# A change to a kernel

A Trainium2 kernel in Tile. Each change is traced through the code before it is run; then its result is given, and at the end why.

## The inputs

From the reference program:

~~~python
D_MODEL = 1024
BATCH = 1
SEQ = 1024
DEPTH = 1
DEC_BATCH = 1
DEC_SEQ = 32
PAST_LEN = 512
CHUNK = 64
HEAD_DIM = 64
ATT_WIDTH = D_MODEL // 2
N_HEADS = ATT_WIDTH // HEAD_DIM
N_KV_HEADS = N_HEADS // 2
GQA_GROUP = N_HEADS // N_KV_HEADS
ROT_DIM = HEAD_DIM // 4
ROPE_THETA = 500000.0
IDX_HEADS = 8
IDX_DIM = 64
TOPK_MAX = 256
RWKV_WIDTH = D_MODEL - ATT_WIDTH
RWKV_HEADS = RWKV_WIDTH // HEAD_DIM
W_LORA = 32
A_LORA = 32
G_LORA = 96
SHIFT_WIDTH = 3 * RWKV_WIDTH + W_LORA + A_LORA + G_LORA
PROJ_WIDTH = N_HEADS * HEAD_DIM + 2 * N_KV_HEADS * HEAD_DIM + IDX_HEADS * IDX_DIM + IDX_DIM + IDX_HEADS + SHIFT_WIDTH
D_FF = 4 * D_MODEL
NORM_EPS = 1e-6
GN_EPS = 64e-5
L2_EPS = 1e-12
kernel_name = 'hybrid_dsa_rwkv7_stream_step'
_drawn_inputs = setup_inputs
def setup_inputs(seed: int = 0) -> dict:
    key = jax.random.key(seed)
    ks = iter(jax.random.split(key, 40))
    def nrm(shape, scale):
        return jax.random.normal(next(ks), shape, jnp.float32) * scale
    L = DEPTH
    return {
        'x_prompt': nrm((BATCH, SEQ, D_MODEL), 1.0),
        'x_sample': nrm((DEC_BATCH, DEC_SEQ, D_MODEL), 1.0),
        'cache_k': nrm((L, DEC_BATCH, PAST_LEN, N_KV_HEADS, HEAD_DIM), 1.0),
        'cache_v': nrm((L, DEC_BATCH, PAST_LEN, N_KV_HEADS, HEAD_DIM), 1.0),
        'cache_kidx': nrm((L, DEC_BATCH, PAST_LEN, IDX_DIM), 1.0),
        'state_wkv': nrm((L, DEC_BATCH, RWKV_HEADS, HEAD_DIM, HEAD_DIM), 0.3),
        'state_shift': nrm((L, DEC_BATCH, 1, SHIFT_WIDTH), 1.0),
        'norm_mix': 1.0 + nrm((L, D_MODEL), 0.02),
        'w_in': nrm((L, D_MODEL, PROJ_WIDTH), D_MODEL ** -0.5),
        'q_gain': 1.0 + nrm((L, HEAD_DIM), 0.02),
        'k_gain': 1.0 + nrm((L, HEAD_DIM), 0.02),
        'kidx_ln_g': 1.0 + nrm((L, IDX_DIM), 0.02),
        'kidx_ln_b': nrm((L, IDX_DIM), 0.02),
        'mu_shift': jax.random.uniform(next(ks), (L, SHIFT_WIDTH), jnp.float32),
        'w0': nrm((L, RWKV_WIDTH), 0.5),
        'w2': nrm((L, W_LORA, RWKV_WIDTH), 0.5 * W_LORA ** -0.5),
        'a0': nrm((L, RWKV_WIDTH), 0.1),
        'a2': nrm((L, A_LORA, RWKV_WIDTH), 0.5 * A_LORA ** -0.5),
        'g2': nrm((L, G_LORA, RWKV_WIDTH), G_LORA ** -0.5),
        'k_k': 0.85 + nrm((L, RWKV_WIDTH), 0.05),
        'k_a': 1.0 + nrm((L, RWKV_WIDTH), 0.05),
        'r_k': nrm((L, RWKV_HEADS, HEAD_DIM), 0.1),
        'ln_x_g': 1.0 + nrm((L, RWKV_WIDTH), 0.02),
        'ln_x_b': nrm((L, RWKV_WIDTH), 0.02),
        'w_out': nrm((L, D_MODEL, D_MODEL), D_MODEL ** -0.5),
        'norm_ffn': 1.0 + nrm((L, D_MODEL), 0.02),
        'w_ff1': nrm((L, D_MODEL, D_FF), D_MODEL ** -0.5),
        'w_ff2': nrm((L, D_FF, D_MODEL), D_FF ** -0.5),
    }
def setup_inputs(seed=0):
    import zlib
    import numpy as np
    out = dict(_drawn_inputs(seed))
    spreads = {}
    factors = {'q_gain': 33.895,
     'kidx_ln_g': 2.737,
     'kidx_ln_b': 3.117,
     'k_k': 25.26,
     'ln_x_g': 7.378,
     'ln_x_b': 7.515,
     'norm_ffn': 3.21}
    for name, (base, spread) in spreads.items():
        noise = np.random.default_rng([zlib.crc32(name.encode()), seed]).standard_normal(out[name].shape)
        drawn = base * np.exp(spread * noise) if base else spread * noise
        out[name] = jnp.asarray(drawn.astype(out[name].dtype))
    for name, factor in factors.items():
        out[name] = (out[name] * factor).astype(out[name].dtype)
    return out
~~~

## The kernel

This version passes the check below. Parts that the changes do not touch are left out, as marked.

~~~python
import numpy as np
T=1056
OUTSHAPES={'y_prompt':(1024,1024),'y_sample':(32,1024),'k_prompt':(1024,256),'v_prompt':(1024,256),'kidx_prompt':(1024,64),
 'wkv_prompt':(8,64,64),'shift_prompt':(1696,),'k_sample':(32,256),'v_sample':(32,256),'kidx_sample':(32,64),'wkv_sample':(8,64,64),'shift_sample':(1696,)}
RAW=['w0','a0','x_prompt','x_sample','cache_k','cache_v','cache_kidx','state_wkv','w_in','w2','a2','g2','w_out','w_ff1','w_ff2']
def rope():
    inv=np.float32(500000.0)**(-np.arange(0,16,2,dtype=np.float32)/np.float32(16))
    pos=np.concatenate([np.arange(1024),512+np.arange(32),np.zeros(96)]).astype(np.float32)
    ang=(pos[:,None]*inv[None,:]).astype(np.float32)
    c=np.cos(ang.astype(np.float64)).astype(np.float32); s=np.sin(ang.astype(np.float64)).astype(np.float32)
    r=np.stack([np.concatenate([c,c],1),np.concatenate([-s,s],1)])
    return np.ascontiguousarray(r.reshape(2,9,128,16).transpose(0,2,1,3))
def gmask():
    s=np.arange(64)
    m=np.zeros((128,128),np.float32)
    m[:64,:64]=s[:,None]<s[None]; m[64:,:64]=m[:64,:64]
    m[:64,64:]=s[:,None]<=s[None]; m[64:,64:]=m[:64,64:]
    return m
def col(v,n=128):
    return np.ascontiguousarray(np.asarray(v).reshape(-1,128).T)
def padc(v):
    o=np.zeros((128,1),np.float32); o[:len(v),0]=v; return o
def shiftcols(v):
    return np.concatenate([padc(v[1536:1600]),padc(v[1600:1696])]+[padc(v[g*512+hp*128:g*512+hp*128+128]) for hp in range(4) for g in range(3)],1)
def pvec(I):
    f=lambda n:I[n][0]
    cols=[col(f('norm_mix')),col(f('norm_ffn')),
          shiftcols(f('mu_shift')),shiftcols(I['state_shift'][0,0,0]),
          col(f('w0')),col(f('a0')),col(f('k_k')),col(f('k_a')),col(f('r_k').reshape(-1)),col(f('ln_x_g')),col(f('ln_x_b'))]
    return np.ascontiguousarray(np.concatenate(cols,1).astype(np.float32))
def pack(I):
    A={n:np.ascontiguousarray(I[n]) for n in RAW}
# ... lines 33 to 39 left out
    A['eye16']=np.tile(np.eye(16,dtype=np.float32).reshape(1,256),(128,1))
# ... lines 41 to 52 left out
AF = mybir.ActivationFunctionType
ALU = mybir.AluOpType
AX = mybir.AxisListType
PSUM = bass.MemoryType.PSUM
DRAM = bass.MemoryType.DRAM
FMAX = 3.4028234663852886e38
BIG = 3.0e38
T = 1056
NT = 9
D = 1024
DEC = -0.5 * float(np.exp(-0.5))
TB = [(0, 352), (352, 352), (704, 352)]
ZB = [(1536, 64), (1600, 96)] + [(g * 512 + hp * 128, 128) for hp in range(4) for g in range(3)]
def rows_of(t):
    return 128 if t < 8 else 32
def keys_of(t):
    return 128 * (t + 1) if t < 8 else 544
class K:
    pass
def runs(o):
    r = []
    for a, n in o:
        if r and r[-1][0] + r[-1][1] == a:
            r[-1] = (r[-1][0], r[-1][1] + n)
        else:
            r.append((a, n))
    return r
def flat(a):
    return a.rearrange("p a b -> p (a b)")
def load_consts(S):
    nc, cp, I = S.nc, S.cp, S.I
    S.ident = cp.tile([128, 128], F32, name="ident")
    S.pv = cp.tile([128, I["pvec"].shape[1]], F32, name="pv")
    S.mhalf = cp.tile([128, 32], F32, name="mhalf")
    nc.gpsimd.memset(S.mhalf, -0.5)
    S.shl = cp.tile([128, 2, 14], F32, name="shl")
def shift_rows(S, rp, ps):
    nc, O = S.nc, S.O
    p = ps.tile([128, 512], F32, name="pr", bufs=PRB)
    nc.tensor.transpose(p[:28, :128], S.shl.rearrange("p a b -> p (a b)"), S.ident)
    so = S.rs.tile([28, 128], F32, name="tmp", bufs=2)
    nc.scalar.copy(so, p[:28, :128])
    for s, o in enumerate((O["shift_prompt"], O["shift_sample"])):
        nc.sync.dma_start(o[0:1536].rearrange("(a b) -> a b", a=12), so[s * 14:s * 14 + 12])
        nc.sync.dma_start(o[1536:1600].rearrange("(a b) -> a b", a=1), so[s * 14 + 12:s * 14 + 13, 0:64])
        nc.sync.dma_start(o[1600:1696].rearrange("(a b) -> a b", a=1), so[s * 14 + 13:s * 14 + 14, 0:96])
def rsqrt_small(S, out, in_, n):
    S.nc.gpsimd.tensor_tensor(out, in_, S.mhalf[:in_.shape[0], :n], op=ALU.pow)
def rms_rows(S, pool, x, xj, gbc, out, r):
    nc = S.nc
    ss = pool.tile([128, 3], F32, name="ss", bufs=2)[:r]
    nc.scalar.activation(xj, x, AF.Square, accum_out=ss[:, 0:1])
    nc.vector.tensor_scalar(ss[:, 1:2], ss[:, 0:1], 1.0 / D, 1e-6, op0=ALU.mult, op1=ALU.add)
    rsqrt_small(S, ss[:, 2:3], ss[:, 1:2], 1)
    nc.vector.scalar_tensor_tensor(out, x, ss[:, 2:3], gbc[:r], op0=ALU.mult, op1=ALU.mult)
def transpose_split(S, ps, tag, xs, hi, lo, t, r):
    nc = S.nc
    for q in range(2):
        pt = ps.tile([128, 4, 128], F32, name=tag, bufs=2)
        for b in range(4):
            f = (q * 4 + b) * 128
            nc.tensor.transpose(pt[:, b, :r], xs[:, f:f + 128], S.ident[:r, :r])
        dst = (slice(None), slice(q * 4, q * 4 + 4), slice(t * 128, t * 128 + r))
        nc.scalar.copy(hi[dst], pt[:, :, :r])
        nc.vector.tensor_tensor(lo[dst], pt[:, :, :r], hi[dst].bitcast(F32), op=ALU.subtract)
def phase_a(S, pwx, pwy, pa, pi, px, xp, ps, late):
    nc, I, O = S.nc, S.I, S.O
    w_in = I["w_in"][0]
    xh = xp.tile([128, 8, T], F32R, name="xh")
    xl = xp.tile([128, 8, T], F32R, name="xl")
    cs = pa.tile([128, NT, 16], F32, name="cs")
    sn = pa.tile([128, NT, 16], F32, name="sn")
    gains = pa.tile([128, 4, 64], F32, name="gains")
    def wprep(tag, o, n, dve=True):
        W = []
        pool, size = {"x": (pwx, 328), "y": (pwy, 512), "z": (late.get("pz"), 128)}[tag]
        for k in range(8):
            raw = pwx.tile([128, 512], F32, name="wraw", bufs=3)
            c = 0
            for a, m in runs(o if isinstance(o, list) else [(o, n)]):
                nc.sync.dma_start(raw[:, c:c + m], w_in[k * 128:(k + 1) * 128, a:a + m])
                c += m
            hi = pool.tile([128, size], F32R, name="wh" + tag, bufs=8)
            lo = pool.tile([128, size], F32R, name="wl" + tag, bufs=8)
            (nc.vector.tensor_copy if dve and k % HIM < HID else nc.scalar.copy)(hi[:, :n], raw[:, :n])
            nc.gpsimd.tensor_tensor(lo[:, :n], raw[:, :n], hi[:, :n].bitcast(F32), op=ALU.subtract)
            W.append((hi, lo))
        return W
    gbc = px.tile([128, D], F32, name="gbc")
    def x_load(t):
        r = rows_of(t)
        x = px.tile([128, D], F32, name="x", bufs=3)[:r]
        nc.sync.dma_start(x, I["x_prompt"][0][t * 128:t * 128 + r] if t < 8 else I["x_sample"][0])
        return x
    def x_tile(t, x):
        r = rows_of(t)
        rms_rows(S, px, x, junk2[:r], gbc, x, r)
        transpose_split(S, ps, "pt", x, xh, xl, t, r)
        if t == 8:
            for i, y in enumerate((xh, xl)):
                nc.gpsimd.tensor_copy(S.xs[:, :, 32 * i:32 * i + 32], y[:, :, 1024:T])
    def proj_tok(z, t, W, n):
        r = rows_of(t)
        acc = ps.tile([128, 512], F32, name="acc", bufs=ACB)
# ... lines 157 to 172 left out
    def rope(z, t, H):
        r = z.shape[0]
        t1 = pa.tile([128, 12, 16], F32, name="rt1", bufs=2)[:r, :H]
        t2 = pa.tile([128, 12, 16], F32, name="rt2", bufs=2)[:r, :H]
        c = cs[:r, t][:, None, :].to_broadcast([r, H, 16])
        s0 = sn[:r, t, 0:8][:, None, :].to_broadcast([r, H, 8])
        s1 = sn[:r, t, 8:16][:, None, :].to_broadcast([r, H, 8])
        nc.gpsimd.tensor_tensor(t1, z[:, :, 0:16], c, op=ALU.mult)
        nc.gpsimd.tensor_tensor(t2[:, :, 0:8], z[:, :, 8:16], s0, op=ALU.mult)
        nc.gpsimd.tensor_tensor(t2[:, :, 8:16], z[:, :, 0:8], s1, op=ALU.mult)
        nc.gpsimd.tensor_tensor(z[:, :, 0:16], t1, t2, op=ALU.add)
    iw = pa.tile([128, NT, 8], F32, name="iw")
    G = S.tk.tile([128, 4096], F32, name="G")
    S.sc, c = {}, 0
    for t in range(4, NT):
        n = 664 if t == 8 else 128 * (t + 1)
        S.sc[t] = G[:, c:c + n]
        c += n
    for t in (2, 3):
        S.sc[t] = S.tk.tile([128, 128 * (t + 1)], F32, name="AR", bufs=4)
    TK = []
    for SL in SLS:
        X = K()
        TK.append(X)
        X.SL, X.exact = SL, SL is SLS[0]
        for a, d in (("cnt", F32), ("nac", I32), ("cnd", I32), ("cns", F32), ("need", F32)):
            setattr(X, a, S.tk.tile([128, len(SL)], d, name=a + str(len(SL))))
        X.off = S.tk.tile([128, 2, len(SL)], F32, name="off" + str(len(SL)))
    ones = S.tk.tile([128, 1], F32, name="ones")
    nc.gpsimd.memset(ones, 1.0)
    junk, junk2 = [S.tk.tile([128, 1024], BF16, name="AR", bufs=4) for _ in range(2)]
    kiA = pi.tile([128, 1024], F32R, name="kiA")
    kiB = pi.tile([128, 1024], F32R, name="kiB")
    ksA = pi.tile([128, 544], F32R, name="ksA")
    ksB = pi.tile([128, 544], F32R, name="ksB")
    KN = {}
    def key_T(A, B, col, src, r):
        pt = ps.tile([128, 512], F32, name="pt", bufs=2)
        nc.tensor.transpose(pt[:, :r], flat(src), S.ident[:r, :r])
        nc.scalar.copy(A[:, col:col + r], pt[:, :r])
        nc.vector.tensor_tensor(B[:, col:col + r], pt[:, :r], A[:, col:col + r].bitcast(F32), op=ALU.subtract)
    def key_tile(t, W):
        r = rows_of(t)
        z = pa.tile([128, 328], F32, name="za", bufs=2)[:r]
# ... lines 217 to 219 left out
        st = pa.tile([128, 8], F32, name="st", bufs=2)[:r]
        nc.vector.tensor_reduce(st[:, 0:1], ik, AX.X, ALU.add)
        nc.vector.tensor_scalar(st[:, 1:2], st[:, 0:1], 1.0 / 64, None, op0=ALU.mult)
        xc = pa.tile([128, 64], F32, name="xc", bufs=2)[:r]
        nc.vector.tensor_scalar(xc, ik, st[:, 1:2], None, op0=ALU.subtract)
        jk = pa.tile([128, 64], F32, name="jk", bufs=2)[:r]
# ... lines 226 to 228 left out
        kn = pa.tile([128, 64], F32, name="kn", bufs=KNB)[:r]
# ... lines 230 to 235 left out
    def key_turn(t):
        r = rows_of(t)
        k2 = pa.tile([128, 2, 64], F32, name="ck", bufs=2)[:r]
        nc.gpsimd.tensor_copy(k2, KN.pop(t)[:, None, :].to_broadcast([r, 2, 64]))
        if t < 8:
            key_T(kiA, kiB, t * 128, k2, r)
        else:
            key_T(ksA, ksB, 512, k2, r)
    def cache_keys():
        for c in range(4):
            ck = pa.tile([128, 2, 64], F32, name="ck", bufs=2)
            for i in range(2):
                nc.sync.dma_start(ck[:, i], I["cache_kidx"][0, 0, c * 128:(c + 1) * 128])
            key_T(ksA, ksB, c * 128, ck, 128)
    def idx_tile(t, W):
        r = rows_of(t)
        z = pa.tile([128, 512], F32, name="zq", bufs=ZQB)[:r]
        proj_tok(z, t, W, 512)
        rope(z.rearrange("p (h d) -> p h d", h=8), t, 8)
        pt = ps.tile([128, 4, 128], F32, name="pt", bufs=2)
        for b in range(4):
            nc.tensor.transpose(pt[:, b, :r], z[:, b * 128:(b + 1) * 128], S.ident[:r, :r])
        qs = late["pj"].tile([128, 4, 2, 128], F32R, name="qs", bufs=2)
# ... lines 259 to 263 left out
        sc = S.sc[t]
        n = keys_of(t)
        A, B = (ksA, ksB) if t == 8 else (kiA, kiB)
        for h in range(8):
            w = iw[:r, t, h:h + 1]
            rl = late["pj"].tile([128, 1024], F32, name="rl", bufs=2)
            for c0 in range(0, n, 512):
                c1 = min(n, c0 + 512)
                pd = ps.tile([128, 512], F32, name="pd", bufs=6 - ACB)
                o = pd[:r, :c1 - c0]
                nc.tensor.matmul(o, qs[:, h // 2, h % 2, :r], A[:, c0:c1], start=True, stop=False)
                nc.tensor.matmul(o, qs[:, h // 2, h % 2, :r], B[:, c0:c1], start=False, stop=True)
                nc.scalar.activation(rl[:r, c0:c1], o, AF.Relu)
            if h == 0:
                nc.vector.tensor_scalar(sc[:r, :n], rl[:r, :n], w, None, op0=ALU.mult)
            else:
                nc.vector.scalar_tensor_tensor(sc[:r, :n], rl[:r, :n], w, sc[:r, :n], op0=ALU.mult, op1=ALU.add)
        if t < 8:
            nc.vector.memset(sc[0:64, n - 64:n], -1e38)
    def count(X, op, get, sc):
        for j, t in enumerate(X.SL):
            r = rows_of(t)
            n = S.sc[t].shape[1]
            nc.vector.tensor_scalar(junk[:r, :n], sc[t][:r, :n], get(j, r), None, op0=op, op1=ALU.add,
                                    accum_out=X.cnt[:r, j:j + 1])
    def topk(X):
        cnt, nac, cnd, need, cns = X.cnt, X.nac, X.cnd, X.need, X.cns
        cf = cnd.bitcast(F32)
        def c_of(j, r):
            return cf[:r, j:j + 1]
        count(X, ALU.is_ge, lambda j, r: 0.0, S.sc)
        nc.vector.tensor_scalar(nac, cnt, 256.0, -1.0, op0=ALU.is_lt, op1=ALU.mult)
        nc.vector.tensor_scalar(cnd, nac, 1 << 30, None, op0=ALU.bitwise_xor)
        yield
        for i in range(30, -1, -1):
            if X.exact:
                count(X, ALU.is_lt, c_of, S.sc)
            else:
                for j, t in enumerate(X.SL):
                    r = rows_of(t)
                    n = S.sc[t].shape[1]
                    nc.scalar.activation(junk2[:r, :n], S.sc[t][:r, :n], AF.Sign, bias=c_of(j, r), scale=-1.0,
                                         accum_out=cnt[:r, j:j + 1])
            nc.vector.tensor_tensor(nac, cnt, X.off[:, 0] if X.exact else X.off[:, 1], op=ALU.is_gt)
            nc.vector.scalar_tensor_tensor(cnd, nac, i, cnd, op0=ALU.logical_shift_left, op1=ALU.bitwise_xor)
            if i:
                nc.vector.tensor_scalar(cnd, cnd, 1 << (i - 1), None, op0=ALU.bitwise_xor)
            yield
        nc.vector.tensor_scalar(need, cf, 1.17549435e-38, None, op0=ALU.is_ge)
        nc.vector.scalar_tensor_tensor(need, cf, -1.17549435e-38, need, op0=ALU.is_le, op1=ALU.add)
        nc.vector.tensor_tensor(cf, cf, need, op=ALU.mult)
        if not X.exact:
            count(X, ALU.is_gt, c_of, S.sc)
            for j, t in enumerate(X.SL):
                r = rows_of(t)
                n = S.sc[t].shape[1]
                s = S.sc[t][:r, :n]
                e = S.eq[j % 2][:r, :n]
                nc.vector.tensor_scalar(e, s, c_of(j, r), BIG, op0=ALU.is_le, op1=ALU.mult)
                nc.vector.tensor_tensor_reduce(out=e, in0=e, in1=s, op0=ALU.add, op1=ALU.min, scale=1.0, scalar=FMAX,
                                               accum_out=cns[:r, j:j + 1])
                yield
            nc.vector.tensor_scalar(need, cnt, 256.0, None, op0=ALU.is_ge)
            nc.vector.tensor_tensor(cns, cns, cf, op=ALU.subtract)
            nc.vector.tensor_tensor(cns, cns, need, op=ALU.mult)
            nc.vector.tensor_tensor(cf, cns, cf, op=ALU.add)
        nc.vector.tensor_scalar(cns, cf, -1.0, None, op0=ALU.mult)
        for j, t in enumerate(X.SL):
            r = rows_of(t)
            g = S.sc[t][:r]
# ... lines 334 to 345 left out
    def norm_tile(t, W, H, gain, dst):
        r = rows_of(t)
        n = H * 64
        z = pa.tile([128, 512], F32, name="zq", bufs=ZQB)[:r, :n]
        proj_tok(z, t, W, n)
        qk = z.rearrange("p (h d) -> p h d", h=H)
        sq = pa.tile([128, 8, 64], F32, name="sq", bufs=1)[:r, :H]
        nc.scalar.square(sq, qk)
        st = pa.tile([128, 2, 8], F32, name="stq", bufs=2)[:r, :, :H]
# ... lines 355 to 361 left out
    def zs_block(i, W, o_, pool, mu1):
        zc, m = ZB[i]
        zm = pool.tile([128, T], F32, name="zm", bufs=ZMB)[:m]
        tm = pool.tile([128, T], F32, name="tm", bufs=ZMB)[:m]
        mu = S.pv[:m, 16 + i:17 + i]
        nc.gpsimd.memset(tm[:, 0:1], 0.0)
        for b, (o, n) in enumerate(TB):
            acc = ps.tile([128, 512], F32, name="acc", bufs=ACB)
# ... lines 370 to 378 left out
            with S.tc.high_priority(EVP) if i in EVI else nullcontext():
                if b == 2:
                    nc.scalar.copy(S.shl[:m, :, zc // 128 + (zc == 1600)], acc[:m, 319:352:32])
                if b in ZMD:
                    nc.vector.tensor_scalar(zm[:, o:o + n], acc[:m, :n], mu1[:m, i:i + 1], None, op0=ALU.mult)
# ... lines 384 to 388 left out
        nc.sync.dma_start(S.zsd[zc:zc + m], zm)
    tk = [topk(X) for X in TK]
    def main():
        pend = [x_load(0)]
        nc.sync.dma_start(gbc, I["norms"][0:1].partition_broadcast(128))
        nc.sync.dma_start(S.ident, I["ident"])
        pend.append(x_load(1))
        nc.vector.memset(S.sc[8][:, 544:664], FMAX)
        for X in TK:
            nc.gpsimd.memset(X.cnt, 0.0)
            nc.gpsimd.memset(X.cns, 0.0)
            for j, t in enumerate(X.SL):
                n = S.sc[t].shape[1]
                for i in range(2):
                    nc.gpsimd.memset(X.off[:, i, j:j + 1], float(n - 256 - 256 * i))
# ... lines 404 to 433 left out
    def step(n):
        for i, g in enumerate(tk):
            m = min(n, left[i])
            left[i] -= m
            for _ in range(m):
                next(g)
    mu1 = pwx.tile([128, 14], F32, name="mu1")
    def main2():
        nc.gpsimd.memset(S.shl, 0.0)
        nc.gpsimd.tensor_scalar(mu1, S.pv[:, 16:30], -1.0, 1.0, op0=ALU.mult, op1=ALU.add)
        W = late["W"]
# ... lines 445 to 449 left out
        for t in range(NT):
            norm_tile(t, Wn, 8, 0, S.qd[t * 128:t * 128 + rows_of(t)])
            if t == 8:
                S.mb[7] = S.mp.tile([128, 1024], BF16, name="mb7")
            step(STEP)
    gs = [("x", [0]), ("y", [2, 5, 8, 11]), ("x", [3, 6]), ("y", [9, 12]), ("x", [4, 7]), ("z", [10]), ("x", [13, 1])]
    def cols(j):
        o = [(1608 + ZB[i][0], ZB[i][1]) for i in gs[j][1]]
        return o, sum(n for _, n in o)
    def main3(pool, j0, j1):
        for j in range(j0, j1):
            W = late["W"]
# ... lines 462 to 476 left out
    def masks():
        for g in tk:
            for _ in g:
                pass
    return main, main2, main3, masks
PAR = (slice(0, 64), slice(64, 128))
def rwkv_setup(S):
    nc, I = S.nc, S.I
    S.gm = S.rs.tile([128, 128], F32, name="gm")
    nc.sync.dma_start(S.gm, I["gmask"])
    S.bones = S.rs.tile([128, 2], F32, name="bones")
    nc.sync.dma_start(S.bones, I["bones"])
    bone2 = S.rs.tile([128, 128], F32, name="tmp", bufs=2)
    nc.sync.dma_start(bone2, I["bone2"])
    S.cen = S.rs.tile([128, 128], F32, name="cen")
    nc.vector.scalar_tensor_tensor(S.cen, bone2, -1.0 / 64, S.ident, op0=ALU.mult, op1=ALU.add)
    S.lm = S.rs.tile([128, 34], F32, name="lm")
    nc.sync.dma_start(S.lm, I["lanes"])
    S.ones = S.rs.tile([128, 64], F32, name="ones")
    nc.gpsimd.memset(S.ones, 1.0)
    S.hv = S.rs.tile([128, 4, 4], F32, name="hv")
# ... lines 498 to 500 left out
    S.g2 = S.rs.tile([96, 512], F32, name="g2")
    nc.sync.dma_start(S.g2, I["g2"][0])
    w = S.rs.tile([32, 2, 512], F32, name="tmp", bufs=2)
    nc.sync.dma_start(w[:, 0], I["w2"][0])
    nc.sync.dma_start(w[:, 1], I["a2"][0])
    S.w3 = S.rs.tile([96, 2, 512], F32R, name="w3")
# ... lines 507 to 509 left out
def eng(S, name, u):
    return S.nc.gpsimd if name in (POOLU0 if u == 0 else POOLU) else S.nc.vector
def rwkv_front(S, u, U, B):
# ... lines 513 to 515 left out
    U.n, U.NC, U.w, U.t0, U.u = n, NC, w, t0, u
    U.done = U.tokens = 0
    wr = S.rs.tile([32, 2, 256], F32, name="tmp", bufs=2)[:, :, :n]
    nc.sync.dma_start(wr[:, 0], S.zsd[1536:1568, t0:t0 + n])
    nc.sync.dma_start(wr[:, 1], S.zsd[1568:1600, t0:t0 + n])
    k_ = S.rs.tile([128, 4, 256], F32, name="k", bufs=1)
    def load(g, z):
        nc.sync.dma_start(z[:, :, :n], S.zsd[g * 512:g * 512 + 512, t0:t0 + n].rearrange("(h p) t -> p h t", p=128))
    load(1, k_)
    nc.scalar.activation(wr[:, 0], wr[:, 0], AF.Tanh)
    wa = S.rs.tile([96, 2, 256], F32R, name="wa", bufs=1)[:, :, :n]
# ... lines 527 to 530 left out
    def tmp():
        return S.rs.tile([128, 4, 256], F32, name="tmp", bufs=2)[:, :, :n]
    def lora(i, out):
        for g in range(2):
            p = S.ps.tile([128, 2, 256], F32, name=S.pr[0], bufs=S.pr[1])
            for h in range(2):
                hp = 2 * g + h
                nc.tensor.matmul(p[:, h, :n], S.w3[:, i, hp * 128:hp * 128 + 128], wa[:, i], start=True, stop=True)
            for h in range(2):
                hp = 2 * g + h
                nc.scalar.activation(out[:, hp], p[:, h, :n], AF.Tanh, scale=0.5, bias=S.hv[:, 2 + i, hp:hp + 1])
    sq = tmp()
    for hp in range(4):
# ... lines 544 to 549 left out
    tha = S.rf.tile([128, 4, 256], F32, name="tha", bufs=1)[:, :, :n]
    lora(1, tha)
    yield
    D1 = S.rf.tile([128, 4, 4, 65], F32, name="D1", bufs=1)[:, :, :NC, :w + 1]
    nc.gpsimd.memset(D1[:, :, :, 0], 0.0)
    for hp in range(4):
# ... lines 556 to 559 left out
    U.stage = 1
    r_ = S.rs.tile([128, 4, 256], F32, name="r", bufs=1)
    load(0, r_)
    r = r_[:, :, :n]
    kk = S.rf.tile([128, 4, 256], F32, name="kk", bufs=1)[:, :, :n]
# ... lines 565 to 568 left out
    Ep = S.rf.tile([128, 4, 4, 65], F32, name="Ep", bufs=1)[:, :, :NC, :w + 1]
# ... lines 570 to 572 left out
    U.PC = S.rs.tile([128, 4, 4], F32, name="PC", bufs=3)
    nc.gpsimd.tensor_copy(U.PC[:, :NC].rearrange("p c h -> p h c"), Ep[:, :, :, w])
    f = tmp()
    for hp in range(4):
# ... lines 577 to 583 left out
    KB = S.P[U.i % 2].tile([128, 4, 4, 2, 64], F32, name="KB", bufs=1)
    U.KB = KB
    if w < 64:
        nc.gpsimd.memset(KB[:, 0, :, :, w:64], 0.0)
    def chunked(dst, a, E, e):
        e.tensor_tensor(dst, a, E, op=ALU.mult)
    def by_chunk(a):
        return a.rearrange("p h (c t) -> p h c t", t=w)
    for par in range(2):
# ... lines 593 to 596 left out
    for hp in range(4):
        nc.vector.scalar_tensor_tensor(rk[:, hp], r[:, hp], S.pv[:, 60 + hp:61 + hp], k[:, hp], op0=ALU.mult, op1=ALU.mult)
    U.bst = head_stat(S, S.ps, rk, n, "bst")
    U.stage = 2
    yield
    U.AR = []
    U.G = S.G[U.i % 2]
    for c in range(NC):
        while B and B.done <= c:
            yield
        AR = S.P[U.i % 2].tile([128, 4, 2, 64], F32, name="AR", bufs=4)
# ... lines 608 to 612 left out
        p = [S.ps.tile([128, 4, 128], F32, name=S.pr[0], bufs=S.pr[1]) for _ in range(2)]
        for hp in range(4):
            for par in range(2):
                nc.tensor.matmul(p[par][:, hp], KB[PAR[par], c, hp].rearrange("p a b -> p (a b)"),
                                 AR[PAR[par], hp].rearrange("p a b -> p (a b)"), start=True, stop=True)
        for par in range(2):
            nc.vector.tensor_tensor(U.G[:, par, c], p[par], S.gm[:, None, :].to_broadcast([128, 4, 128]), op=ALU.mult)
# ... lines 620 to 622 left out
    U.finish = lane_inverse(S, U, nc.vector if u in DINV else nc.gpsimd)
    S.fronts += 1
    yield
def rwkv_prelude(S, rp, U):
    nc = S.nc
    n, t0 = U.n, U.t0
    U.v = v = rp.tile([128, 4, 256], F32, name="v", bufs=2)[:, :, :n]
    nc.sync.dma_start(v, S.zsd[1024:1536, t0:t0 + n].rearrange("(h p) t -> p h t", p=128))
    U.zg = zg = rp.tile([96, 256], F32, name="zg", bufs=2)
    nc.sync.dma_start(zg[:, :n], S.zsd[1600:1696, t0:t0 + n])
    nc.scalar.activation(zg[:, :n], zg[:, :n], AF.Tanh, scale=0.5)
    nc.vector.tensor_scalar(zg[:, :n], zg[:, :n], 0.5, 0.5, op0=ALU.mult, op1=ALU.add)
def rwkv_tokens(S, rp, ps, U, c):
    nc, w = S.nc, U.w
    KBs = rp.tile([128, 2, 4, 64], F32, name="KBs", bufs=TOKB)
    VU = rp.tile([128, 2, 4, 64], F32, name="VU", bufs=TOKB)
    if w < 64:
        nc.gpsimd.memset(VU, 0.0)
    for par in range(2):
        p = ps.tile([128, 4, 64], F32, name=TOKP[0], bufs=TOKP[1])
        for hp in range(4):
            nc.tensor.transpose(p[:, hp], U.KB[PAR[par], c, hp].rearrange("p a b -> p (a b)"), S.ident[PAR[par], PAR[par]])
        nc.scalar.copy(KBs[:, par], p)
    p = ps.tile([64, 4, 2, 64], F32, name=TOKP[0], bufs=TOKP[1])
    for hp in range(4):
        nc.tensor.transpose(p[:w, hp].rearrange("p a b -> p (a b)"), U.v[:, hp, c * w:c * w + w], S.ident)
    for par in range(2):
        nc.scalar.copy(VU[par * 64:par * 64 + w, par], p[:w, :, par])
    U.tokens = c + 1
    return KBs, VU
def rwkv_join(S, ps, U):
    nc = S.nc
    X1 = U.X1.rearrange("p (c h) t -> p c h t", c=4)
    def pc():
        return ps.tile([128, 512], F32, name="pr", bufs=PRB).rearrange("p (a b c) -> p a b c", a=4, b=4)
    p = pc()
    for cc in range(4):
        for hp in range(4):
            for par, b in ((0, 64), (1, 0)):
                nc.tensor.matmul(p[b + 32:b + 64, cc, hp], U.G[b:b + 32, par, cc, hp, 32:64], X1[b:b + 32, cc, hp],
                                 start=True, stop=True)
    for par, b in ((0, 64), (1, 0)):
        nc.scalar.copy(X1[b + 32:b + 64], p[b + 32:b + 64])
    p = pc()
    for cc in range(4):
        for hp in range(4):
# ... lines 669 to 671 left out
    for par, b in ((0, 64), (1, 0)):
        nc.scalar.copy(U.G[b:b + 32, par, :, :, 32:64], p[b:b + 32])
def head_stat(S, ps, sq, n, name="rn"):
    nc = S.nc
    nt = (n + 127) // 128
    r = min(n, 128)
    p = ps.tile([128, 2, 4, 2], F32, name=S.pr[0], bufs=S.pr[1])
    for t in range(nt):
        for hp in range(4):
            nc.tensor.matmul(p[:r, t, hp], sq[:, hp, t * 128:t * 128 + r], S.bones, start=True, stop=True)
    rn = S.rs.tile([128, 16], F32, name=name, bufs=3)[:r, :nt * 8]
    nc.vector.tensor_copy(rn, p[:r, :nt].rearrange("p a b c -> p (a b c)"))
    return rn
def head_bcast(S, ps, rn, n):
    nc = S.nc
    r, nt = rn.shape[0], rn.shape[1] // 8
    x = S.rs.tile([128, 2, 4, 128], F32, name="tmp", bufs=2)[:r, :nt]
    nc.scalar.copy(x.rearrange("p a b (c d) -> p (a b c) d", c=2), rn[:, :, None].to_broadcast([r, nt * 8, 64]))
    for g in range(2):
        p = ps.tile([128, 2, 256], F32, name=S.pr[0], bufs=S.pr[1])
        for h in range(2):
            for t in range(nt):
                nc.tensor.transpose(p[:, h, t * 128:t * 128 + r], x[:, t, 2 * g + h], S.ident[:r, :r])
        yield g, p[:, :, :n]
def lane_inverse(S, U, eng):
    nc = S.nc
    t0 = S.rf2.tile([128, 1024], F32, name="L", bufs=1)
    t1 = S.rf2.tile([128, 1024], F32, name="Yl", bufs=1)
    tm = S.rf2.tile([128, 64], F32, name="tl", bufs=1)
    G = U.G
    def v(t, o, m, w):
        return t[:, o:o + m * w].rearrange("p (a b) -> p a b", a=m)
# ... lines 704 to 707 left out
    def part(par, p, b):
        return G[p:p + 32, par, :, :, 32 * b:32 * b + 32].rearrange("p c h t -> p (c h) t")
# ... lines 710 to 724 left out
    def finish():
        def pj():
            return S.ps.tile([128, 16, 32], F32, name=S.pr[0], bufs=S.pr[1])
# ... lines 728 to 742 left out
        if U.w == 64:
            U.X1 = S.P[0].tile([128, 16, 32], F32, name="X1", bufs=1)
# ... lines 745 to 748 left out
def rwkv_back(S, rp, ps, U, state):
    nc, I, O = S.nc, S.I, S.O
    n, NC, w, u = U.n, U.NC, U.w, U.u
    G, AR = U.G, U.AR
    y = rp.tile([128, 4, 4, 64], F32, name="y", bufs=YB)
    def pc():
        return ps.tile([128, 512], F32, name="pc", bufs=1)
    def quarter(p):
        return p[:, 0:256].rearrange("p (a b) -> p a b", a=4)
# ... lines 758 to 762 left out
    if u == 4:
        st = rp.tile([128, 4, 64], F32, name="st", bufs=3)
        si = S.rs.tile([64, 8, 64], F32, name="tmp", bufs=2)
        nc.sync.dma_start(si, I["state_wkv"][0, 0].rearrange("h v k -> v h k"))
        p = quarter(pc())
        for hp in range(4):
            nc.tensor.transpose(p[:, hp], si[:, 2 * hp:2 * hp + 2].rearrange("p a b -> p (a b)"), S.ident[0:64, 0:64])
        nc.scalar.copy(st, p)
    for c in range(NC):
        KBs, VU = tok[c]
# ... lines 773 to 775 left out
        for hp, par in pairs:
            a, b = PAR[par], PAR[1 - par]
            nc.tensor.matmul(pR[b, hp], G[a, par, c, hp, 0:64], VU[a, par, hp], start=(hp == 0), stop=(first and hp == 3))
        if not first:
            for hp, par in pairs:
                a, b = PAR[par], PAR[1 - par]
                nc.tensor.matmul(pR[b, hp], AR[c][a, hp, 0], st[a, hp], start=False, stop=(hp == 3))
        rh = rp.tile([128, 4, 64], F32, name="rh", bufs=2)
# ... lines 784 to 786 left out
        for hp in range(4):
            for par in range(2):
                b = PAR[1 - par]
                nc.tensor.matmul(pU[b, hp], G[b, par, c, hp, 0:64], rh[b, hp], start=True, stop=True)
        nc.vector.tensor_copy(VU[64:128, 0], pU[64:128])
        nc.scalar.copy(VU[0:64, 1], pU[0:64])
        yield
        pS = quarter(pc())
        for hp in range(4):
            for par in range(2):
                nc.tensor.matmul(pS[PAR[par], hp], KBs[:, par, hp], VU[:, par, hp], start=True, stop=True)
        sn = rp.tile([128, 4, 64], F32, name="st", bufs=3)
        pcb = U.PC[:, c][:, :, None].to_broadcast([128, 4, 64])
        if first:
            nc.vector.tensor_tensor(sn, pS, pcb, op=ALU.mult)
        else:
            nc.vector.tensor_tensor(sn, pS, st, op=ALU.add)
            nc.vector.tensor_tensor(sn, sn, pcb, op=ALU.mult)
        yield
        pY = quarter(ps.tile([128, 512], F32, name="pr", bufs=PRB))
        for hp, par in pairs:
            nc.tensor.matmul(pY[PAR[par], hp], VU[:, par, hp], G[:, par, c, hp, 64:128], start=(hp == 0), stop=(first and hp == 3))
        if not first:
            for hp, par in pairs:
                a = PAR[par]
                nc.tensor.matmul(pY[a, hp], st[a, hp], AR[c][a, hp, 1], start=False, stop=(hp == 3))
        nc.scalar.copy(y[:, :, c], pY)
        st = sn
        U.done = c + 1
# ... lines 816 to 819 left out
        if c + 2 < NC:
            tok.append(rwkv_tokens(S, rp, ps, U, c + 2))
        elif U.next and TOKN and len(U.next.tok) < U.next.NC:
            U.next.tok.append(rwkv_tokens(S, rp, ps, U.next, len(U.next.tok)))
        yield
    U.done = 4
    state["st"] = st
    if u >= 3:
        p = pc()[0:64].rearrange("p (a b c) -> p a b c", a=2, b=4)
        p2 = ps.tile([128, 512], F32, name="pr", bufs=PRB)[0:64].rearrange("p (a b c) -> p a b c", a=2, b=4)
        for hp in range(4):
            nc.tensor.transpose(p[:, 0, hp], st[0:64, hp], S.ident[0:64, 0:64])
        for hp in range(4):
            nc.tensor.transpose(p2[:, 1, hp], st[64:128, hp], S.ident[64:128, 64:128])
        so = S.rs.tile([64, 4, 2, 64], F32, name="tmp", bufs=2)
# ... lines 835 to 840 left out
    U.y = y
    yield
def rwkv_norm(S, rp, ps, U):
# ... lines 844 to 848 left out
    sq = S.rs.tile([128, 4, 256], F32, name="tmp", bufs=2)[:, :, :n]
    for g in range(2):
        p = ps.tile([128, 2, 256], F32, name="pr", bufs=PRB)[:, :, :n]
# ... lines 852 to 866 left out
    for g in range(2):
        p = ps.tile([128, 2, 256], F32, name="pr", bufs=PRB)[:, :, :n]
# ... lines 869 to 874 left out
YB = 2
JOFF = 1000
def rwkv_all(S, order):
    state = {"st": None}
    S.units = units = [K() for _ in order]
    fronts = []
    for i, U in enumerate(units):
        U.i, U.stage, U.tok = i, 0, []
        U.next = units[i + 1] if i + 1 < len(units) else None
        fronts.append(rwkv_front(S, order[i], U, units[i - 2] if i > 1 else None))
    def ahead(i):
        for _ in fronts[i]:
            if units[i].stage == 2 and i + 1 < len(order) and PRE and i >= PREI:
                break
            yield
        else:
            return
        yield
        for _ in range(PRE):
            next(fronts[i + 1])
            yield
        yield from fronts[i]
    def norm(i):
        if i >= 0:
            yield from rwkv_norm(S, S.P[0], S.ps, units[i])
        if 0 <= i + 2 < len(order):
            rwkv_prelude(S, S.P[0], units[i + 2])
    def first():
        U = units[0]
# ... lines 904 to 910 left out
        U.begun = True
# ... lines 912 to 915 left out
    for i in range(-2, len(order) + 1):
        gens = []
        B = front = None
        if i > 0:
            back = rwkv_back(S, S.P[0], S.ps, units[i], state) if i < len(order) else None
        if i >= -1:
            gens.append(norm(i - 1))
            if back:
                B = units[max(i, 0)]
# ... lines 925 to 935 left out
def attn_load(S, j, samp):
# ... lines 937 to 939 left out
    for which in "kv":
        if samp:
            x = S.at.tile([128, 5, 64], F32, name=which + "s", bufs=1)
            nc.sync.dma_start(x[:, 0:4], I["cache_" + which][0, 0, :, j].rearrange("(t p) d -> p t d", p=128))
            nc.sync.dma_start(x[0:32, 4], O[which + "_sample"][:, cs])
        else:
            x = S.rs.tile([128, 8, 64], F32, name=which + "p", bufs=1)
# ... lines 947 to 949 left out
def attn_all(S, ap, ps):
    nc, I, O = S.nc, S.I, S.O
    items = [(j, t) for j in range(4) for t in ORD]
    J, W = {}, {}
    def prep(j, samp):
        nt, n, sx = (5, 544, "s") if samp else (8, 1024, "p")
        kt, vt = S.kv.pop((j, samp), None) or attn_load(S, j, samp)
        A, B = [ap.tile([128, 1024], F32R, name=x, bufs=1)[:, :n] for x in ("K", "Kl")]
        for t0 in range(0, nt, 4):
            t1 = min(nt, t0 + 4)
            p = ps.tile([128, 512], F32, name="ptr", bufs=PTB)
            r = 32 if t0 == 4 and samp else 128
            k2 = ap.tile([128, 4, 2, 64], F32, name="k2", bufs=1)
# ... lines 963 to 970 left out
    def query(k):
# ... lines 972 to 977 left out
        w.m = ap.tile([128, 8], F32, name="m", bufs=3)[:r]
        q = ap.tile([128, 128], F32, name="q", bufs=2)[:r]
        nc.sync.dma_start(q, S.qd[t * 128:t * 128 + r, j * 128:j * 128 + 128])
        p = ps.tile([128, 512], F32, name="ptr", bufs=PTB)[0:64, 0:256]
        for h in range(2):
            nc.tensor.transpose(p[:, h * 128:h * 128 + r], q[:, h * 64:h * 64 + 64], S.ident[:r, :r])
        w.Q = X = ap.tile([128, 2, 128], F32R, name="Q", bufs=2)
# ... lines 985 to 987 left out
    def scores(k, h):
        j, t = items[k]
        w = W[k]
        r, n, X = w.r, w.n, w.Q
        A, _, B = J[j, t == 8]
        w.s[h] = s = ap.tile([128, 1024], F32, name="s", bufs=XPB)[:r, :n]
        m = w.m[:, h * 3:h * 3 + 2]
        for i, c0 in enumerate(range(0, n, 512)):
            c1 = min(n, c0 + 512)
            pd = ps.tile([128, 512], F32, name="pd", bufs=PDB)[:r, :c1 - c0]
# ... lines 998 to 1003 left out
    def inverse_sums(k):
        w = W[k]
        nc.vector.reciprocal(w.m[:, 6:8], w.m[:, 6:8])
        w.x = ap.tile([128, 2, 64], F32, name="x", bufs=2)[:w.r]
        nc.gpsimd.tensor_copy(w.x, w.m[:, 6:8][:, :, None].to_broadcast([w.r, 2, 64]))
    def turn(k, g):
# ... lines 1010 to 1012 left out
        p = ps.tile([128, 2, 2, 128], F32, name="ptr", bufs=PTB)
        hi = ap.tile([128, 2, 2, 128], F32, name="ph", bufs=PH)
# ... lines 1015 to 1021 left out
    def product(k, g, nk, x, hi):
# ... lines 1023 to 1025 left out
        if g == 0:
            w.pb = ps.tile([128, 512], F32, name="po", bufs=1)
            w.po = w.pb[:, 0:r]
        po = w.po
        V = J[j, t == 8][1]
# ... lines 1031 to 1038 left out
        t1 = ap.tile([128, 128], F32, name="t1", bufs=2)[:, :r]
# ... lines 1040 to 1043 left out
    def begin(k):
        j, t = items[k]
        if t == 8 or t == 0:
            prep(j, t == 8)
        query(k)
        yield
        for h in range(2):
            scores(k, h)
            yield
        inverse_sums(k)
        yield
    N = len(items)
# ... lines 1056 to 1073 left out
def split_w(S, raw, hi, lo, i):
    nc = S.nc
    nc.scalar.copy(hi, raw)
    (nc.vector if i % 2 else nc.gpsimd).tensor_tensor(lo, raw, hi.bitcast(F32), op=ALU.subtract)
WORD = (6, 7, 0, 1, 2, 3, 4, 5)
SLOT = ("k", "r", "w3", "tha", "kk", "L", "Yl", "D1", "Ep")
def slot(S, i, dt):
    return (S.rs if i < 3 else S.rf2 if SLOT[i] in ("L", "Yl") else S.rf).tile([128, D], dt, name=SLOT[i], bufs=1)
def load_w_out(S):
    S.wraw = {}
    for i, k in enumerate(WORD):
        S.wraw[k] = raw = slot(S, i, F32)
        S.nc.sync.dma_start(raw, S.I["w_out"][0, k * 128:k * 128 + 128])
def split_w_out(S):
    S.wout = {}
    g = S.P[1].tile([128, 4, D], F32R, name="G")
    b = S.P[1].tile([128, 2, D], F32R, name="KB")
    for i, k in enumerate(WORD):
# ... lines 1092 to 1094 left out
        else:
            hi = [S.P[1].tile([128, 512], F32R, name="AR", bufs=4) for _ in range(2)]
# ... lines 1097 to 1102 left out
        S.wout[k] = hi, lo
def project(S, t, x, o, of, tag):
    nc, I, ps = S.nc, S.I, S.ps
# ... lines 1106 to 1119 left out
    for g in range(2):
        acc = ps.tile([128, 512], F32, name=tag, bufs=2)
# ... lines 1122 to 1138 left out
def project_early(S, rp, tiles):
    o2 = rp.tile([128, 2, 2, 8, 128], F32R, name="G")
    x2 = rp.tile([128, 2, D], F32, name="KB", bufs=1)
    for i, t in enumerate(tiles):
        project(S, t, x2[:, i % 2], o2[:, i % 2], lambda: rp.tile([128, 4, 128], F32, name="AR", bufs=4), "pr")
        yield
def phase_c(S, pools, ps):
    nc, tc, I, O = S.nc, S.tc, S.I, S.O
    with tc.tile_pool(name="hn", bufs=1) as hp_, tc.tile_pool(name="w1", bufs=1) as w1p:
        def load_w1(p, n, f, i):
            raw = p.tile([128, 8, 128], F32, name="w1r", bufs=n)
            nc.sync.dma_start(raw, I["w_ff1"][0, :, f:f + 128].rearrange("(k p) f -> p k f", p=128))
            hi = p.tile([128, 8, 128], F32R, name="w1h", bufs=n)
            lo = p.tile([128, 8, 128], F32R, name="w1l", bufs=n)
            split_w(S, raw, hi, lo, i)
            return hi, lo
        hh = hp_.tile([128, 8, T], F32R, name="hh")
        hl = hp_.tile([128, 8, T], F32R, name="hl")
        with tc.tile_pool(name="wg", bufs=1) as wg, tc.tile_pool(name="wp", bufs=1) as wp:
            gbc = wg.tile([128, D], F32, name="gbc")
            of = lambda: wp.tile([128, 4, 128], F32, name="of", bufs=2)
            for t in CORD:
                r = rows_of(t)
                o = None if t in EARLYT else wp.tile([128, 2, 8, 128], F32R, name="o2", bufs=2)
                x = wp.tile([128, D], F32, name="xr", bufs=2)[:r]
# ... lines 1164 to 1169 left out
                xj = S.rs.tile([128, D], F32, name="tmp", bufs=2)[:r]
# ... lines 1171 to 1175 left out
        with tc.tile_pool(name="ff", bufs=1) as fp:
            ya = fp.tile([128, 8, T], F32, name="ya")
            NE = 8
            for e in range(NE):
                H2 = []
                for b in range(4):
                    f0 = (e * 4 + b) * 128
                    w1h, w1l = W1.pop() if W1 else load_w1(fp, 2, f0, b)
                    h2h = fp.tile([128, T], F32R, name="h2h", bufs=5)
                    h2l = fp.tile([128, T], F32R, name="h2l", bufs=5)
                    H2.append((h2h, h2l))
                    for o, n in TB:
                        acc = ps.tile([128, 512], F32, name="pd", bufs=PDB)[:, :n]
# ... lines 1189 to 1193 left out
                        rl = fp.tile([128, 352], F32, name="rl", bufs=3)[:, :n]
# ... lines 1195 to 1198 left out
                for m_ in range(8):
                    c = slice(m_ * 128, m_ * 128 + 128)
                    raw = fp.tile([128, 4, 128], F32, name="w2r", bufs=2)
                    nc.sync.dma_start(raw, I["w_ff2"][0, e * 512:e * 512 + 512, c].rearrange("(k p) f -> p k f", p=128))
                    w2h = fp.tile([128, 4, 128], F32R, name="w2h", bufs=3)
                    w2l = fp.tile([128, 4, 128], F32R, name="w2l", bufs=3)
                    split_w(S, raw, w2h, w2l, m_)
                    for o, n in TB:
                        acc = ps.tile([128, 512], F32, name=("pr", "po", "pr", "pc")[o // 352 + m_ & 3], bufs=2 if o // 352 + m_ & 1 == 0 else 1)[:, :n]
# ... lines 1208 to 1218 left out
                    if e == NE - 1:
                        for t0, nt in ((0, 4), (4, 4), (8, 1)):
                            r = rows_of(t0)
                            h = fp.tile([r, nt, 128], F32, name="hres%d" % r, bufs=HRB)
                            nc.scalar.dma_start(h, S.hd[t0 * 128:t0 * 128 + nt * r, c].rearrange("(t p) f -> p t f", p=r))
                            pt = ps.tile([128, 4, 128], F32, name="ptr", bufs=PTB)[:r, :nt]
# ... lines 1225 to 1229 left out
STEP = 1
PREI = 0
F0 = 200
F1 = 0
HRB = 4
EVP = 300
EVI = (13, 1)
PRP = 0
EARLYT = (0, 1, 2)
CORD = (3, 0, 4, 1, 5, 2, 8, 7, 6)
TOKP = ("pr", 2)
TOKN = 1
PRB = 2
PDB = 2
PTB = 2
PRE = 2
EARLYF = 3
MA = 8
ATT0 = 0
BOFF = 300
TOKB = 3
FOFF = 0
EARLY = 0
POOLU0 = ('k','tha','KB0')
POOLU = ('tha',)
RORD = (0, 1, 2, 3, 4)
RAT = 1
XPB = 3
DINV = ()
ORD = [8,0,1,2,3,4,5,7,6]
ZQB = 3
ACB = 2
HIM = 2
HID = 0
ZMD = ()
PHM = 2
PHD = (1,)
ZMB = 2
EI = 5
SLS = ((2,3,4,8),(5,6,7))
IDXO = (2,3,4,5,8,6,7)
PH = 4
AHEAD = 6
LAG = 3
WBT = 3
CKT = 6
LAGT = 3
KNB = 5
OFF = 0
def body(tc, I, O, dbg=None):
    nc = tc.nc
    S = K()
    S.nc, S.tc, S.I, S.O, S.dbg = nc, tc, I, O, dbg or {}
    pool = lambda **kw: tc.tile_pool(bufs=1, **kw)
    with pool(name="const") as cp, pool(name="dram", space=DRAM) as dp:
        S.cp, S.dp = cp, dp
        load_consts(S)
        S.qd = dp.tile([T, 512], F32, name="qd")
        S.zsd = dp.tile([1696, T], F32, name="zsd")
        S.od = dp.tile([1024, T], F32, name="od")
        S.hd = dp.tile([T, 1024], F32, name="hd")
        def opened(name, side="left"):
            p = pool(name=name, side=side)
            return p, p.__enter__()
        def close(*ps):
            for p in ps:
                p.__exit__(None, None, None)
        mask, S.mp = opened("mask")
        mp = S.mp
        S.mb = {t: mp.tile([rows_of(t), keys_of(t)], BF16, name=f"mb{t}") for t in range(NT) if t != 7}
        S.xs = mp.tile([128, 8, 64], F32R, name="mb7")
        p1a, S.tk = opened("p1a", "right")
        with pool(name="xnt") as xp, pool(name="psA", space=PSUM) as ps:
# ... lines 1303 to 1316 left out
            eq = te.tile([128, 2, 1024], F32, name="KB")
# ... lines 1318 to 1340 left out
        rb, rp = opened("rb")
        at, S.at = opened("at")
        rf2, S.rf2 = opened("rf2", "right")
        psb = pool(name="psB", space=PSUM)
        S.ps = ps = psb.__enter__()
        S.pr = ("pr", PRB)
        class P1:
            def tile(self, shape, dt, name, bufs=1):
                return (te if name == "KB" else S.tk).tile(shape, dt, name=name, bufs=bufs)
        S.P = [rp, P1()]
        S.G = [rp.tile([128, 2, 4, 4, 128], F32, name="G")]
# ... lines 1352 to 1360 left out
        S.G.append(S.tk.tile([128, 2, 4, 4, 128], F32, name="G"))
# ... lines 1362 to 1380 left out
SHAPES = [(1, 1024, 1024), (1, 32, 1024), (1, 1, 1024, 4, 64), (1, 1, 1024, 4, 64), (1, 1, 1024, 64),
          (1, 1, 8, 64, 64), (1, 1, 1, 1696), (1, 1, 32, 4, 64), (1, 1, 32, 4, 64), (1, 1, 32, 64),
          (1, 1, 8, 64, 64), (1, 1, 1, 1696)]
def kernel(**inputs):
# ... lines 1385 to 1389 left out
    for n, a in ins.items():
        arrays[f"in_{n}_dram"] = a
        I[n] = nc.dram_tensor(f"in_{n}_dram", a.shape, mybir.dt.from_np(a.dtype), kind="ExternalInput").ap()
    for i, (n, s) in enumerate(OUTSHAPES.items()):
        O[n] = nc.dram_tensor(f"out_{i}_dram", s, F32, kind="ExternalOutput").ap()
# ... lines 1395 to 1399 left out
~~~

## The check

Each version is built for the chip and then run in the instruction-level simulator with its race detector on. The run must end, and the outputs must be finite and agree with the reference within bounds. A version can fail by a data race, a semaphore race, a deadlock, NaN or inf, wrong values, a read of memory that it has not written, or a refusal by the build. The simulator fills memory that was never written with NaN and refuses most reads of bytes that still belong to an earlier tile. Tile gives a tile its slot at its first write; tiles of one tag take their slots in the order in which the code first writes them, while other ready work may be reordered; a deadlock over slots is found when the kernel is built.

## Change 1, to the kernel above

~~~diff
--- before.py
+++ after.py
@@ -197,7 +197,7 @@
         X.SL, X.exact = SL, SL is SLS[0]
         for a, d in (("cnt", F32), ("nac", I32), ("cnd", I32), ("cns", F32), ("need", F32)):
             setattr(X, a, S.tk.tile([128, len(SL)], d, name=a + str(len(SL))))
-        X.off = S.tk.tile([128, 2, len(SL)], F32, name="off" + str(len(SL)))
+        X.off = S.tk.tile([128, len(SL)], F32, name="off" + str(len(SL)))
     ones = S.tk.tile([128, 1], F32, name="ones")
     nc.gpsimd.memset(ones, 1.0)
     junk, junk2 = [S.tk.tile([128, 1024], BF16, name="AR", bufs=4) for _ in range(2)]
@@ -297,14 +297,18 @@
         yield
         for i in range(30, -1, -1):
             if X.exact:
-                count(X, ALU.is_lt, c_of, S.sc)
+                count(X, ALU.is_ge, c_of, S.sc)
+                nc.vector.tensor_scalar(nac, cnt, 256.0, float(1 << i), op0=ALU.is_lt, op1=ALU.mult)
+                nc.vector.scalar_tensor_tensor(cnd, nac, (1 << i) >> 1, cnd, op0=ALU.bitwise_xor, op1=ALU.bitwise_xor)
+                yield
+                continue
             else:
                 for j, t in enumerate(X.SL):
                     r = rows_of(t)
                     n = S.sc[t].shape[1]
                     nc.scalar.activation(junk2[:r, :n], S.sc[t][:r, :n], AF.Sign, bias=c_of(j, r), scale=-1.0,
                                          accum_out=cnt[:r, j:j + 1])
-            nc.vector.tensor_tensor(nac, cnt, X.off[:, 0] if X.exact else X.off[:, 1], op=ALU.is_gt)
+            nc.vector.tensor_tensor(nac, cnt, X.off, op=ALU.is_gt)
             nc.vector.scalar_tensor_tensor(cnd, nac, i, cnd, op0=ALU.logical_shift_left, op1=ALU.bitwise_xor)
             if i:
                 nc.vector.tensor_scalar(cnd, cnd, 1 << (i - 1), None, op0=ALU.bitwise_xor)
@@ -399,8 +403,7 @@
             nc.gpsimd.memset(X.cns, 0.0)
             for j, t in enumerate(X.SL):
                 n = S.sc[t].shape[1]
-                for i in range(2):
-                    nc.gpsimd.memset(X.off[:, i, j:j + 1], float(n - 256 - 256 * i))
+                nc.gpsimd.memset(X.off[:, j:j + 1], float(n - 512))
         Wa = wprep("x", [(1536, 72), (768, 256)], 328, False)
         nc.sync.dma_start(cs, I["rope"][0])
         nc.sync.dma_start(sn, I["rope"][1])
@@ -634,15 +637,14 @@
     nc.vector.tensor_scalar(zg[:, :n], zg[:, :n], 0.5, 0.5, op0=ALU.mult, op1=ALU.add)
 def rwkv_tokens(S, rp, ps, U, c):
     nc, w = S.nc, U.w
-    KBs = rp.tile([128, 2, 4, 64], F32, name="KBs", bufs=TOKB)
+    KBs = rp.tile([128, 4, 2, 64], F32, name="KBs", bufs=TOKB)
     VU = rp.tile([128, 2, 4, 64], F32, name="VU", bufs=TOKB)
     if w < 64:
         nc.gpsimd.memset(VU, 0.0)
-    for par in range(2):
-        p = ps.tile([128, 4, 64], F32, name=TOKP[0], bufs=TOKP[1])
-        for hp in range(4):
-            nc.tensor.transpose(p[:, hp], U.KB[PAR[par], c, hp].rearrange("p a b -> p (a b)"), S.ident[PAR[par], PAR[par]])
-        nc.scalar.copy(KBs[:, par], p)
+    p = ps.tile([128, 4, 2, 64], F32, name=TOKP[0], bufs=TOKP[1])
+    for hp in range(4):
+        nc.tensor.transpose(p[:, hp].rearrange("p a b -> p (a b)"), U.KB[:, c, hp].rearrange("p a b -> p (a b)"), S.ident)
+    nc.scalar.copy(KBs, p)
     p = ps.tile([64, 4, 2, 64], F32, name=TOKP[0], bufs=TOKP[1])
     for hp in range(4):
         nc.tensor.transpose(p[:w, hp].rearrange("p a b -> p (a b)"), U.v[:, hp, c * w:c * w + w], S.ident)
@@ -794,7 +796,7 @@
         pS = quarter(pc())
         for hp in range(4):
             for par in range(2):
-                nc.tensor.matmul(pS[PAR[par], hp], KBs[:, par, hp], VU[:, par, hp], start=True, stop=True)
+                nc.tensor.matmul(pS[PAR[par], hp], KBs[:, hp, par], VU[:, par, hp], start=True, stop=True)
         sn = rp.tile([128, 4, 64], F32, name="st", bufs=3)
         pcb = U.PC[:, c][:, :, None].to_broadcast([128, 4, 64])
         if first:
~~~

### Trace

1. The diff, hunk by hunk.
   - `X.off` goes from `[128, 2, len(SL)]` to `[128, len(SL)]`, same tag.
   - In `topk`, the exact branch counts with `is_ge`, writes `nac` (I32) as a 0-or-2^i word, xors it into `cnd`, yields and continues. The other branch reads `X.off` whole.
   - In `main`, one memset per column of `X.off` replaces two.
   - `rwkv_tokens`: `KBs` becomes `[128, 4, 2, 64]`. Four full transposes into one `pr` tile and one copy replace eight half transposes, two `pr` tiles and two copies.
   - `rwkv_back`: the `pS` matmul reads `KBs[:, hp, par]`.

2. `X.off`. The old slice `X.off[:, 1]` held `float(n - 256 - 256 * 1)`, that is n-512. The new memset writes `float(n - 512)` to all 128 rows of column j. `cnt` and `X.off` are both `[128, 3]` in the inexact group. For t=5, n=768 and the constant is 256 either way. The exact group no longer reads `off`, and the remaining reader finds every column written. This closes equal.

3. Exact search on real rows. The old test is `#(s < c) > n - 256`. With finite scores, #(s >= c) = n - #(s < c), so it equals `#(s >= c) < 256`. For t=2, n=384: old #lt > 128, new #ge < 256, the same. `count` with `is_ge` and add accumulation is already the form of the first count, and here it takes the per-row scalar that the `is_gt` count also takes.

4. The bit update. Old at i=30: `nac` is 0 or 1, shifted by 30, xored into `cnd`, then 2^29 is xored. New: `nac` is 0 or 2^30; `(1 << 30) >> 1` is 2^29; nac xor 2^29 xor `cnd` is the same word. At i=15 the words are 2^15 and 2^14. At i=0, `(1 << 0) >> 1` is 0, which matches the skipped `if i`. A power of two survives fp32 and the conversion to I32 exactly. Both operations of the second instruction are bitwise on I32 tiles, and the Trainium skill's page on DVE scalar operands says raw-bit mode is exact on the 32-bit lane and takes an immediate as a raw pattern. Real rows are right.

5. Yields. The first count yields once and each of the 31 trips yields once, both before and after; `continue` skips nothing but the common tail. So `step`, which calls `next(g)`, sees the same number of steps. Part of the step accounting is left out, but the number does not change.

6. Rows that no count writes. `SLS[0]` is (2,3,4,8), so the exact group holds t=8, where `rows_of(8)` is 32. `accum_out=X.cnt[:r, j:j + 1]` then writes rows 0-31 of column 3 only. Rows 32-127 keep `nc.gpsimd.memset(X.cnt, 0.0)`. Yet the updates of `nac` and `cnd` run over all 128 rows. Does the equivalence of step 3 hold there? It needs #ge + #lt = n; here the counter is 0 under both names, while n is 664. The old test was 0 > 408, false. The new test is 0 < 256, true. The two differ.

7. These rows by hand.
   - Start: count 0 < 256, so `nac` = -1, and `cnd` = 0xFFFFFFFF xor 2^30 = 0xBFFFFFFF.
   - Old, i=30: `nac` 0, then xor 2^29 gives 0x9FFFFFFF; i=29 gives 0x8FFFFFFF; each trip clears one more bit. At the end 0x80000000, which is -0.0 and finite.
   - New, i=30: `nac` = 2^30, so 0xBFFFFFFF xor 2^30 xor 2^29 = 0xDFFFFFFF. i=29: xor 2^29 xor 2^28 gives 0xEFFFFFFF. Middle, i=15: 0xFFFF7FFF becomes 0xFFFFBFFF. Last, i=0: 0xFFFFFFFE xor 1 = 0xFFFFFFFF.
   - As fp32, 0xFFFFFFFF has all exponent bits set and a nonzero mantissa: it is a NaN.

8. Who reads it as a float? After the loop, `nc.vector.tensor_scalar(need, cf, 1.17549435e-38, None, op0=ALU.is_ge)` reads `cf`, the F32 view, over all 128 rows, NaN included. The compares give `need` = 0, but `nc.vector.tensor_tensor(cf, cf, need, op=ALU.mult)` forms NaN times 0, which is NaN. The exact group skips the `if not X.exact` repair, and `nc.vector.tensor_scalar(cns, cf, -1.0, None, op0=ALU.mult)` writes NaN in `cns` rows 32-127, column 3. So three float instructions read NaN and two write it, on every schedule and for every input.

9. Does it reach an output? `g = S.sc[t][:r]` limits the mask to 32 rows for t=8; the lines after that are left out. Printed per-row uses are cut to `:r`, so the outputs themselves may well stay finite. The failure is therefore a NaN on the way. The passing kernel uses finite stand-ins throughout (`-1e38`, `BIG`, `FMAX`).

10. `rwkv_tokens`. `p` is `[128, 4, 2, 64]`, 512 fp32 or 2 KiB per partition: one bank, four 128-column transposes at disjoint columns. The input `U.KB[:, c, hp]` flattens to [128,128], the 128x128 identity matches it, and the output column is partition par*64+d. Hence `p[:, hp, par, d]` is the old half-transpose value. First trip c=0, hp=0 covers columns 0-127; last hp=3 covers 384-511. One copy moves it to `KBs`, whose size per partition is unchanged. Both halves of `KB` were read before as well, and the w=32 tail is set by `nc.gpsimd.memset(KB[:, 0, :, :, w:64], 0.0)`; the main writes are left out.

11. `pr` slots. One tile fewer of tag `pr` is taken per call, and its reader, the scalar copy, follows at once. The tag has two slots and no tile is held longer across another's first write. No slot cycle appears.

12. Reader. `KBs[:, hp, par]` is [128, 64] contiguous with K over the 128 token rows, the same operand as the old `KBs[:, par, hp]`. The `pS` matmul is consistent with the new layout.

13. Weighing. The transpose merge and the `off` shrink close. The certain fault is in the rows past 32 of t=8's column: the new test turns a constant count of 0 into a threshold word 0xFFFFFFFF, which is then read and multiplied as fp32. The only way to a pass is that NaN in unused rows goes unchecked, since step 9 suggests that it stays out of the outputs. The forecast is a NaN on the way, met in the exact group's tail in `topk`.

Verdict before the run: it produces NaN or inf (chance of passing: 24 in 100).

### Result

The version produced NaN or inf.

~~~text
NonfiniteError: cnd4_117 has 96 nan elements, 18.75%
~~~

## Trying a fix

Steps 6 and 7 found it: `cnd4_117` is the exact group's `cnd`, whose 128 by 4 elements make 96 equal to 18.75%, rows 32-127 of t=8's column. A constant 256 would end at 0x7FFFFFFF, also NaN, so the counter must rise after the sign test.

~~~diff
--- before.py
+++ after.py
@@ -295,4 +295,6 @@
         nc.vector.tensor_scalar(nac, cnt, 256.0, -1.0, op0=ALU.is_lt, op1=ALU.mult)
         nc.vector.tensor_scalar(cnd, nac, 1 << 30, None, op0=ALU.bitwise_xor)
+        if X.exact:
+            nc.vector.memset(cnt, 256.0)
         yield
         for i in range(30, -1, -1):
~~~

The unused rows keep 0 for the sign test and 256 afterwards, so `nac` is 0 on every trip and `cnd` runs from 0xBFFFFFFF down to 0x80000000, the old finite path. Each count overwrites all real rows before they are read. The memset adds a tracked write on the same engine and no space. What remains is a second fault behind the first, in the integer immediates or the merged transposes; neither looks likely. Chance of passing: 88 in 100.

The patched version passed the check.

The run confirms that a 256 written between the sign test and the loop leaves no NaN that the check meets; the patched version was not run on a chip. The patch cures the fault and keeps every hunk, for one extra memset of four columns. "so the counter must rise" is too strong: overwriting the idle rows of `cnd` after the loop and before `need` is computed should do too, though that was not run. The merged transposes passed only together with the rest.

## Why change 1 failed

The float tail of `topk` reads `cnd` through its fp32 view `cf` over all 128 rows, and a NaN there fails the check even in rows past the 32 that `g` takes; the 96 elements of the message are exactly those rows. Before the change the loop's 0 > 408 was false, which kept the idle word finite. On a chip the NaN likely reaches no output, so that only the check objects to it: the Trainium skill's Vector engine page gives each partition its own lane, and `g` is cut to 32 rows. The mask lines are left out.

The trace in hindsight. Steps 6 and 7 decided it, and their words and counts hold; only "each trip clears one more bit" in step 7 is false for the old path's trip at i=0, which clears none. Step 8 is false in "three float instructions read NaN": four printed ones read `cf`, namely the `is_ge`, the `is_le`, the multiply by `need` and the multiply by -1.0 into `cns`; two do write NaN, as stated. The result settles the doubt of step 13, that NaN in unused rows might go unchecked. Step 9 leaned on left-out mask lines, and step 10 on the left-out writes of `KB`. The merged transposes and smaller `off` stand in the patched version too.

To carry over. When a count test is turned round, from elements below to elements at or above, run it also on rows that no count writes, with their memset value, to the last trip, and where a later instruction reads those rows as fp32, check that the resulting word is finite.
